# A change to a kernel

A Trainium2 kernel in raw Bass. Each change is traced through the code before it is run; then its result is given, and at the end why.

## The inputs

From the reference program:

~~~python
D_MODEL = 1024
BATCH = 1
SEQ = 256
DEPTH = 2
N_META = 16
EXPAND = 2
D_INNER = EXPAND * D_MODEL
BLOCK = 128
ROPE_THETA = 10000.0
EPS = 1e-6
NEG_INF = -1e30
MLA_HEADS = 8
MLA_Q_RANK = 384
MLA_KV_RANK = 256
MLA_NOPE = 128
MLA_ROPE = 64
MLA_QK = MLA_NOPE + MLA_ROPE
MLA_V = 128
MLA_WIDTH = MLA_HEADS * MLA_V
SWA_HEADS = 8
SWA_KV_HEADS = 2
SWA_REP = SWA_HEADS // SWA_KV_HEADS
SWA_HEAD_DIM = 128
SWA_WINDOW = 128
SWA_WIDTH = SWA_HEADS * SWA_HEAD_DIM
SWA_KV_WIDTH = SWA_KV_HEADS * SWA_HEAD_DIM
LRU_WIDTH = D_INNER
LRU_BLOCKS = 16
LRU_BLOCK_DIM = LRU_WIDTH // LRU_BLOCKS
LRU_C = 8.0
CONV_WIDTH = 4
CONV_PAD_LEFT = 2
CONV_PAD_RIGHT = 1
EVEN_SPLITS = (MLA_Q_RANK, MLA_KV_RANK, MLA_ROPE, SWA_WIDTH, SWA_KV_WIDTH, SWA_KV_WIDTH, D_INNER)
EVEN_IN = MLA_Q_RANK + MLA_KV_RANK + MLA_ROPE + SWA_WIDTH + 2 * SWA_KV_WIDTH + D_INNER
ODD_SPLITS = (LRU_WIDTH, D_INNER)
ODD_IN = LRU_WIDTH + D_INNER
N_EVEN = (DEPTH + 1) // 2
N_ODD = DEPTH // 2
CHUNK = 64
def setup_inputs(seed=0):
    out = dict(first_inputs(seed))
    for name, value in second_inputs(seed + 1).items():
        if name != "x":
            out[name + "_2"] = value
    return out
def setup_inputs(seed=0):
    import zlib
    import numpy as np
    out = dict(_drawn_inputs(seed))
    spreads = {}
    factors = {'norm_g': 7.154,
     'mla_g_q_lat': 8.0,
     'mla_g_kv_lat': 8.0,
     'mla_g_qn': 8.0,
     'mla_g_kn': 8.0,
     'swa_g_qn': 8.0,
     'swa_g_kn': 8.0,
     'swa_sink': 8.0,
     'lru_b_a': 64.0,
     'lru_b_x': 62.419,
     'lb_logits_2': 200.0,
     'hgrn_norm_2': 200.0,
     'lru_conv_b': 8.0,
     'ffn1_norm_2': 8.0,
     'ffn1_w_gate_2': 7.73,
     'ffn1_w_up_2': 7.203,
     'ffn1_w_down_2': 7.214,
     'mix_norm_2': 36.601,
     'pool_w_2': 5.001,
     'pool_scale_2': 51.553,
     'w_pool_proj_2': 4.983,
     'ffn2_norm_2': 8.0,
     'ffn2_w_gate_2': 7.696,
     'ffn2_w_up_2': 7.245,
     'ffn2_w_down_2': 7.247,
     'w_hgrn_proj_2': 3.05}
    for name, (base, spread) in spreads.items():
        noise = np.random.default_rng([zlib.crc32(name.encode()), seed]).standard_normal(out[name].shape)
        drawn = base * np.exp(spread * noise) if base else spread * noise
        out[name] = jnp.asarray(drawn.astype(out[name].dtype))
    for name, factor in factors.items():
        out[name] = (out[name] * factor).astype(out[name].dtype)
    return out
~~~

## The kernel

This version passes the check below. Parts that the changes do not touch are left out, as marked.

~~~python
from contextlib import ExitStack, contextmanager
import numpy as np
import concourse.bass as bass
from concourse import mybir
F32 = mybir.dt.float32
F32R = mybir.dt.float32r
U32 = mybir.dt.uint32
ALU = mybir.AluOpType
ACT = mybir.ActivationFunctionType
AX_X = mybir.AxisListType.X
P = 128
D = 1024
DC = D // P
N_META = 16
SEQ = 256
T1 = N_META + SEQ
T2 = SEQ
EPS = 1e-6
LAYERS = 2
NEVER = -1e30
RING = 6
RAW = 3
LEAD = 4
FIRST = 2
SLAB = 8 * P
FF = 2816 // P
FFN_SLABS = 3 * FF
HEADS = 4
HD = HEADS * T2
LEVELS = (1, 2, 4, 8, 16, 32, 64, 128)
M_F, M_I, M_Q, M_U, M_OG, M_G, M_PW, M_MIX = 0, 4, 8, 12, 16, 20, 32, 37
MIX_SLABS = M_MIX + 2 * DC
LAYER_SLABS = 2 * FFN_SLABS + MIX_SLABS + 1
# ... lines 34 to 46 stand in the diff
    return (0, 8, 20, 32)[g]
def o_gate(g):
    return (4, 12, 24, 36)[g]
def o_out(g):
    return (16, 28)[g]
O_SLABS = 56
LRU_SLABS = 8
WHOLE_SLABS = LRU_SLABS + 8
WHOLE = 4
O_RING = O_SLABS - WHOLE_SLABS
def odd_source():
    ring, lru, out = [0] * O_RING, [], []
    for g in range(GROUPS):
        for r in range(4):
            ring[o_u(g) + r] = (0, 10, 20, 34)[g] + r
            ring[o_gate(g) + r] = (4, 14, 28, 38)[g] + 3 * (r // 2) + r % 2
            if g < 2:
                ring[o_out(g) + r] = (24, 44)[g] + r
            else:
                out.append((48, 52)[g - 2] + r)
        lru += [(4, 14, 28, 38)[g] + 3 * p + 2 for p in range(2)]
    return ring, lru + out
ODD_TILES = []
for _g in range(GROUPS):
    ODD_TILES += [(4 + _r, "u", 4 * _g + _r, 0) for _r in range(4)]
    for _r in range(4):
        ODD_TILES += [(4 + (4 * (4 * _g + _r) + _q) % 3, "lru", 4 * _g + _r, _q) for _q in range(4)] + [(7, "gate", 4 * _g + _r, 0)]
def odd_place(kind, n, q=0):
    banks = [t[0] for t in ODD_TILES]
    at = [t[1:] for t in ODD_TILES].index((kind, n, q))
    older = [i for i in range(at) if banks[i] == banks[at]]
    return banks[at], ODD_TILES[older[-1]][1:] if older else None
OUT_AFTER = {1: 0, 3: 1}
NH = 8
# ... lines 81 to 103 left out
    def step(self, ins):
        self.up(ins)
        self.wait()
# ... lines 107 to 115 left out
def program(nc, stream, x0, cols, rope, mats, band, levels, inv_count, out):
    slabs = stream.shape[0]
    ncols = cols.shape[1]
    with ExitStack() as ctx:
# ... lines 120 to 123 left out
        PS = ctx.enter_context(nc.psum_tensor("PS", [P, 8, 512], F32))
# ... lines 125 to 138 left out
        C = sb("C", [P, ncols])
# ... lines 140 to 144 left out
        qscale = sb("qscale", [P, 2 * NH, 3])
        gain = sb("gain", [P, 1])
        fixed = sb("fixed", [P, 1])
        eps_col = fixed[:, 0:1]
# ... lines 149 to 169 left out
        XG, RT = part(2, 2, T1), part(2, T1)
# ... lines 171 to 175 left out
        UR = zf[:, 6:8, :]
# ... lines 177 to 217 left out
        csq_ready, css_done, croot_ready = sem("csq_ready"), sem("css_done"), sem("croot_ready")
        cf_ready, chi_ready, clo_ready = sem("cf_ready"), sem("chi_ready"), sem("clo_ready")
        usq_ready, uss_done, ums_ready, uroot_ready, uout_ready = sem("usq_ready"), sem("uss_done"), sem("ums_ready"), sem("uroot_ready"), sem("uout_ready")
        us_read, qms_ready, qroot_ready = sem("us_read"), sem("qms_ready"), sem("qroot_ready")
# ... lines 222 to 230 left out
        ksig_ready, ps_ready, ex_ready = sem("ksig_ready"), sem("ps_ready"), sem("ex_ready")
        m_ready, lv_done, a_ready = sem("m_ready"), sem("lv_done"), sem("a_ready")
        d_ready, dhi_ready, dlo_ready = sem("d_ready"), sem("dhi_ready"), sem("dlo_ready")
        phi_ready, plo_ready = sem("phi_ready"), sem("plo_ready")
        o_done, osq_ready, oss_done, odiag_ready, ospread_done, oms_ready, oroot_ready = sem("o_done"), sem("osq_ready"), sem("oss_done"), sem("odiag_ready"), sem("ospread_done"), sem("oms_ready"), sem("oroot_ready")
        hg_ready, ghi_ready, glo_ready = sem("hg_ready"), sem("ghi_ready"), sem("glo_ready")
        mf_ready, mhi_ready, mlo_ready = sem("mf_ready"), sem("mhi_ready"), sem("mlo_ready")
        sums_ready = sem("sums_ready")
        xhi_done, xlo_done, xsq_ready, xss_ready = sem("xhi_done"), sem("xlo_done"), sem("xsq_ready"), sem("xss_ready")
        xss_done, xroot_ready, rsb_ready = sem("xss_done"), sem("xroot_ready"), sem("rsb_ready")
        ga_ready, up_ready, f_out = sem("ga_ready"), sem("up_ready"), sem("f_out")
        out_ready, stored = sem("out_ready"), sem("stored")
        START2 = Slab(0, 0).at(E_SLABS + O_RING)
        TURN2, SLOT2 = START2.turn, START2.slot
        XR2 = 8
        LAYER_TURNS = LAYER_SLABS // RING
        XO = N_META
        def layer_slab(lay, k):
            return Slab(lay * LAYER_TURNS + TURN2, SLOT2).at(k)
        K_FFN = (0, FFN_SLABS + MIX_SLABS)
        K_MIX = FFN_SLABS
        def ffn_g(f):
            return 2 * f if f < 2 else 5 + 3 * (f - 2)
        def ffn_d(f):
            return 7 + 3 * (f - 1) if f else 4
        def mix_p(m):
            return M_MIX + (2 * m - 1 if m else 0)
        def mix_o(m):
            return M_MIX + min(2 * m + 2, 2 * DC - 1)
        def even(k):
            return Slab(0, 0).at(k)
        def odd(k):
            return Slab(0, 0).at(E_SLABS + k)
        def highs(s):
            return s.n + 1
# ... lines 266 to 277 stand in the diff
        def roots_before(i):
            return sum(kind in KEYS for kind, _ in UNITS[:i])
        def turns_before(i):
            return sum(kind != "mk" for kind, _ in UNITS[:i])
        block = ctx.enter_context(nc.Block())
        @block.sync
        def _(sp):
            sp.dma_start(X[:], x0).then_inc(x_loaded, 16)
            sp.dma_start(ident[:], mats[:, 2, :]).then_inc(p_loaded, 16)
            sp.dma_start(C[:], cols).then_inc(p_loaded, 16)
            for s in range(RAW):
                sp.dma_start(raw[:, s, :], stream[s]).then_inc(landed[s], 16)
            sp.dma_start(TAB[:], rope).then_inc(c_loaded, 16)
            for i, m in enumerate((swap64, swap128)):
                sp.dma_start(m, mats[:, i, :]).then_inc(c_loaded, 16)
            first = -(-(E_SLABS + O_RING) // RAW)
            for n in range(RAW, first * RAW):
                sp.wait_ge(lo_ready, n - RAW + 1)
                source = EVEN_SOURCE[n] if n < E_SLABS else E_SLABS + RING_SOURCE[n - E_SLABS] if n < E_SLABS + O_RING else n + WHOLE_SLABS
                sp.dma_start(raw[:, n % RAW, :], stream[source]).then_inc(landed[n % RAW], 16)
            with sp.Fori(first, (slabs - WHOLE_SLABS) // RAW) as turn:
                for s in range(RAW):
                    sp.wait_ge(lo_ready, turn * RAW + s - RAW + 1)
                    sp.dma_start(raw[:, s, :], stream[turn * RAW + s + WHOLE_SLABS]).then_inc(landed[s], 16)
            for n in range((slabs - WHOLE_SLABS) // RAW * RAW, slabs - WHOLE_SLABS):
                sp.wait_ge(lo_ready, n - RAW + 1)
                sp.dma_start(raw[:, n % RAW, :], stream[n + WHOLE_SLABS]).then_inc(landed[n % RAW], 16)
            for c in range(DC):
                sp.wait_ge(out_ready, c + 1)
                sp.dma_start(out[:, c, :], zf[:, c, 0:T2]).then_inc(stored, 16)
            sp.wait_ge(stored, 16 * DC)
        @block.gpsimd
        def _(pool):
            step = Count(pool, pool_step)
# ... lines 312 to 314 left out
            pool.memset(qscale[:], 1.0).then_inc(consts, 1)
# ... lines 316 to 323 left out
            pool.wait_ge(uout_ready, len(UNITS))
            pool.dma_start(MASK, band).then_inc(m_loaded, 16)
            pool.wait_ge(x_ready, 4)
            for i in range(WHOLE_SLABS):
# ... lines 328 to 331 left out
                pool.dma_start(WL[:, i % WHOLE, :], stream[E_SLABS + WHOLE_SOURCE[i]]).then_inc(whole_landed[i % WHOLE], 16)
# ... lines 333 to 365 left out
        def _(act):
# ... lines 367 to 372 left out
            def norm(v, xr, T, xo):
# ... lines 374 to 380 left out
                act.activation(warm[:, 1:2], warm[:, 0:1], ACT.Sqrt)
                act.wait_ge(ms_ready, v + 1)
                w, n = tiles(T)
                act.activation(rs[0:w, 0:n], rs[0:w, 0:n], ACT.Sqrt).then_inc(root_ready, 1)
# ... lines 385 to 388 left out
            def enter(xr, col, last=False):
# ... lines 390 to 392 left out
                def high(c):
                    act.wait_ge(x_ready, xr + c // 2 + 1)
                    act.activation(zH[:, c, 0:T2], X[:, c, XO:], ACT.Copy, scale=C[:, bass.ds(col + c, 1)]).then_inc(xhi_done, 1)
# ... lines 396 to 403 left out
            def root(e, columns=False):
                act.activation(warm[:, 1:2], warm[:, 0:1], ACT.Sqrt)
                act.wait_ge(xss_done, e + 1)
                last = act.activation(rsb, PS[:, 0, 0:T2], ACT.Sqrt, bias=eps_col, scale=1.0 / D)
                if columns:
                    last = act.activation(rsc, PS[:, 1, 0:2], ACT.Sqrt, bias=eps_col, scale=1.0 / D)
# ... lines 410 to 429 left out
            def mixer(lay, e):
# ... lines 431 to 438 left out
                def later(k):
# ... lines 440 to 446 left out
                    elif k < M_G:
                        h = k - M_OG
                        hn = lay * C_LAYER + C2 + C_HN + h
                        act.activation(heads(og, h), at, ACT.Copy, scale=C[:, hn:hn + 1])
                        last = act.activation(heads(Ee, h), at, ACT.Tanh, scale=0.5)
                    else:
                        last = act.activation(gt[:, k - M_G, :], at, ACT.Tanh, scale=0.5)
# ... lines 454 to 456 left out
                act.preload_act_table_set("natural_log_exp_and_others")
# ... lines 458 to 462 left out
                step.step(act.activation(Ee[:], Ee[:], ACT.Exp, scale=-1.0))
                act.activation(Lg[:], Ee[:], ACT.Ln, bias=1.0).then_inc(fsig_ready, 1)
# ... lines 465 to 471 left out
                for h in range(4):
                    step.up(act.activation(heads(Pf, h), heads(Lg, h), ACT.Abs, bias=lb[:, 10, lay, h:h + 1]))
                step.wait()
                step.step(act.activation(Pf[:], Pf[:], ACT.Exp, scale=-1.0))
                split(base.at(M_I + 3 + LEAD))
                act.activation(Pf[:], Pf[:], ACT.Ln, bias=1.0).then_inc(mixf_ready, 1)
                for k in range(M_Q, M_U):
                    later(k)
                def exps(j, m):
                    act.wait_ge(ps_ready, lay * 8 + j + 1)
                    ml, mr = tree(M, m)
                    if j:
                        act.wait_ge(lv_done, lay * 9 + j + 1)
                        act.activation(ml, tree(Sf, m)[0], ACT.Exp).then_inc(ex_ready, 1)
                    act.activation(mr, tree(Pf, m)[1], ACT.Exp).then_inc(ex_ready, 1)
# ... lines 487 to 489 left out
                act.activation(Kt[:], Sf[:], ACT.Exp).then_inc(ksig_ready, 1)
# ... lines 491 to 494 left out
                for t in range(2):
                    last = act.activation(V[:, t, :], PS[:, 2 + t, :], ACT.Copy, scale=rsc[:, t:t + 1])
# ... lines 497 to 507 left out
                for g in range(4):
                    ps = lay * C_LAYER + C2 + C_PS + g
                    last = act.activation(pH[:, g, :], PS[:, 6 + g // 2, (g % 2) * T2:(g % 2 + 1) * T2], ACT.Copy,
                                          scale=C[:, ps:ps + 1])
# ... lines 512 to 516 left out
                act.activation(warm[:, 1:2], warm[:, 0:1], ACT.Sqrt)
                act.wait_ge(oms_ready, lay + 1)
                act.activation(rms[:], rms[:], ACT.Sqrt).then_inc(oroot_ready, 1)
# ... lines 520 to 524 left out
                    split(base.at(mix_p(m) + LEAD))
                    if m:
                        split(base.at(mix_o(m - 1) + LEAD))
                    act.wait_ge(mf_ready, lay * DC + m + 1)
                    act.activation(hH[:, m % 2, 0:T2], hf[:, m % 2, :], ACT.Copy).then_inc(mhi_ready, 1)
                split(base.at(mix_o(DC - 1) + LEAD))
            def job(s, jobs):
                split(s.at(LEAD))
                act.wait_ge(w_used, s.n + 1)
                for j, dst, rows, width in jobs:
                    act.activation(dst, PS[0:rows, 4 + j % 4, 0:width], ACT.Copy).then_inc(job_out, 1)
            def unit_squares(i):
                kind, j = UNITS[i]
                b, pair = i % 2, slice(2 * j, 2 * j + 2)
                act.wait_ge(job_out, {"pe": 6, "sk": J_KS + 2, "sq": J_QS[2 * j + 1] + 1, "mk": J_K + 2 * j + 2, "mq": J_Q + 2 * j + 6}[kind])
                if i >= 2:
                    act.wait_ge(uss_done, i - 1)
                    if kind != "mk":
                        act.wait_ge(uout_ready, i - 1)
                if kind == "pe":
                    act.activation(SQPE[0:64], PE_[0:64], ACT.Square)
                    last = act.activation(XG[:, b, 0, :], PE_[:], ACT.Copy, scale=C[:, C_KR:C_KR + 1])
                elif kind == "mk":
                    last = act.activation(usq[b][:, 0:2, :], KN[:, pair, :], ACT.Square)
                elif kind == "mq":
                    act.activation(usq[b][:, 0:2, :], QN[:, pair, :], ACT.Square)
                    act.activation(usq[b][:, 2, :], QR[:, j, :], ACT.Square)
                    last = act.activation(XG[:, b, 0, :], QR[:, j, :], ACT.Copy, scale=C[:, C_QR:C_QR + 1])
                else:
                    src, g = (KS[:, 0:2, :], C_SK) if kind == "sk" else (QS[:, pair, :], C_SQ)
                    act.activation(usq[b][:, 0:2, :], src, ACT.Square)
                    last = act.activation(XG[:, b, :, :], src, ACT.Copy, scale=C[:, g:g + 1])
                last.then_inc(usq_ready, 1)
            def unit_root(i):
# ... lines 559 to 566 stand in the diff
                act.wait_ge(job_out, 5)
# ... lines 568 to 578 stand in the diff
                    if p in UNIT_AT:
                        unit_root(UNIT_AT.index(p))
                def swa_query(i):
                    job(even(e_qs(i)), [(J_QS[i], QS[:, i, :], P, T1)])
                    units_at(e_qs(i))
                for i in range(2):
                    job(even(E_KS + i), [(J_KS + i, KS[:, i, :], P, T1)])
                    units_at(E_KS + i)
# ... lines 587 to 598 stand in the diff
                    units_at(E_Q + i)
                for i in range(2):
                    job(even(E_V + i), [(J_V + 3 * i + t, VM[0:m, t, 512 * i:512 * i + 512], m, 512) for t, (_, m) in enumerate(ROWS)])
# ... lines 602 to 609 stand in the diff
                    b, kind = n % 2, n // NH
                    if n >= 2:
                        act.wait_ge(t_done, n - 1)
                    for t, (_, m) in enumerate(ROWS):
                        act.wait_ge(nb_ready, 3 * n + t + 1)
                        act.activation(SB[b][0:m, t, 0:T1], PS[0:m, t, 0:T1], ACT.Exp, bias=stat[0:m, b, 1, t:t + 1],
                                       scale=qscale[0:m, n, t:t + 1], accum_out=stat[0:m, b, 2, t:t + 1]).then_inc(e_done, 1)
                    if kind:
                        act.activation(stat[0:96, b, 3, :], stat[0:96, b, 1, :], ACT.Exp,
                                       bias=C[0:96, C_SINK + n - NH:C_SINK + n - NH + 1]).then_inc(sink_done, 1)
                def gate(n):
                    act.wait_ge(w_used, even(E_G + n).n + 1)
                    act.activation(G[:, n, :], PS[:, 7, 0:T1], ACT.Tanh, scale=0.5).then_inc(ga_tanh, 1)
                def take_pt(n):
                    b = n % 2
                    act.wait_ge(t_done, n + 1)
                    if n >= 2:
                        act.wait_ge(pv_done, n - 1)
                    act.activation(PT[b][0:96, 0:2, :], PS[0:96, 3:5, 0:T1], ACT.Copy)
                    act.activation(PT[b][0:80, 2, :], PS[0:80, 5, 0:T1], ACT.Copy).then_inc(pt_ready, 1)
                def high(n):
                    act.wait_ge(y_ready, n + 1)
                    if n == NH:
                        act.wait_ge(w_used, even(E_G + 15).n + 1)
                    act.activation(YH[:, y_slot(n), :], G[:, n, :], ACT.Copy).then_inc(yhi_ready, 1)
                for n in range(2 * NH):
                    split(even(E_G + n + LEAD))
                    exps(n)
                    if n == 3:
                        act.wait_ge(m_loaded, 16)
                        for t in range(3):
                            act.activation(maskR[t], MASK[:, t, :], ACT.Copy)
                        act.activation(identR, ident[:], ACT.Copy).then_inc(mr_ready, 1)
                    gate(n)
# ... lines 644 to 646 left out
                for k in range(16):
                    split(even(E_O + k + LEAD))
                    if k < NH:
                        high(NH + k)
                    if k == 1:
                        act.wait_ge(sp_d, 1)
                        act.activation(sp[:, 1], sp[:, 0], ACT.Exp, scale=-1.0).then_inc(sp_a, 1)
                        act.wait_ge(lb_d, 1)
                        act.activation(lb[:, 1], lb[:, 0], ACT.Exp).then_inc(lb_a, 1)
                    if k == 3:
                        act.wait_ge(lb_d, 2)
                        act.activation(lb[:, 7], lb[:, 5], ACT.Ln).then_inc(lb_a, 1)
                        act.activation(lb[:, 8], lb[:, 6], ACT.Ln).then_inc(lb_a, 1)
            def odd_layer():
                def tap(g, r):
# ... lines 662 to 668 left out
                    act.activation(XC[:, g % 2, r, :], PS[:, odd_bank("u", n), 0:T1], ACT.Identity, scale=C[:, w:w + 1],
                                   bias=C[:, C_CB + n:C_CB + n + 1]).then_inc(tap_done, 1)
                def gates(g, r):
# ... lines 672 to 674 left out
                    for q in range(4):
                        act.wait_ge(lru_done, 4 * n + q + 1)
                        d = q // 2
                        bias = (C_BX if q % 2 else C_BA) + 16 * d + n
                        dst = (LI if q % 2 else LW)[:, g % 2, 2 * r + d, :]
                        act.activation(dst, PS[:, odd_bank("lru", n, q), 0:T1], ACT.Tanh, scale=0.5,
                                       bias=C[:, bias:bias + 1]).then_inc(lru_out, 1)
                def output_gate(g, r):
# ... lines 683 to 688 left out
                    act.activation(GS[:, r, :], PS[:, odd_bank("gate", n), 0:T2], ACT.Tanh, scale=0.5).then_inc(gs_ready, 1)
                def decay(g, r):
                    k = 4 * g + r
                    act.wait_ge(lru_out, 4 * k + 4)
                    for d in range(2):
                        n = 16 * d + k
                        last = act.activation(LA[:, g % 2, 2 * r + d, :], LW[:, g % 2, 2 * r + d, :], ACT.Exp, scale=sp[:, 1, n:n + 1],
                                              bias=sp[:, 1, n:n + 1])
                    last.then_inc(la_ready, 1)
                def tau(g, r):
                    k = 4 * g + r
                    act.wait_ge(la_ready, k + 1)
                    for d in range(2):
                        n = 16 * d + k
                        lw = LW[:, g % 2, 2 * r + d, :]
                        last = act.activation(lw, lw, ACT.Tanh, scale=sp[:, 3, n:n + 1], bias=sp[:, 3, n:n + 1])
                    last.then_inc(tau_ready, 1)
                def roots(g):
                    act.wait_ge(tau_ready, 4 * g + 4)
                    if g < LAST:
                        act.activation(LW[:, g % 2], LW[:, g % 2], ACT.Sqrt, scale=0.25).then_inc(sw_ready, 1)
                    else:
                        for r in range(4):
                            lw = LW[:, g % 2, 2 * r:2 * r + 2, :]
                            act.activation(lw, lw, ACT.Sqrt, scale=0.25).then_inc(sw_ready, 1)
# ... lines 714 to 771 left out
        def _(dve):
# ... lines 773 to 777 left out
            def norm(v, xr, T, xo, col):
# ... lines 779 to 782 left out
                step.step(dve.reciprocal(rs[0:w, 0:n], rs[0:w, 0:n]))
# ... lines 784 to 798 left out
            def residual(n, s, scale, j):
# ... lines 800 to 806 left out
                dve.scalar_tensor_tensor(xs, PS[:, j, :].rearrange("p (c t) -> p c t", c=2), scale, xs,
# ... lines 808 to 816 left out
            def enter(e, n, s, scale, col):
# ... lines 818 to 821 left out
                residual(n, s, scale, 0)
                residual(n, s, scale, 1)
                low(0)
                low(1)
                residual(n, s, scale, 2)
                low(2)
                low(3)
                residual(n, s, scale, 3)
# ... lines 830 to 834 left out
            def root(e, columns=False):
                dve.wait_ge(xroot_ready, e + 1)
                if columns:
                    dve.reciprocal(rsc, rsc)
                dve.reciprocal(rsb, rsb).then_inc(rsb_ready, 1)
# ... lines 840 to 864 left out
            def mixer(lay, e, col):
# ... lines 866 to 959 left out
                step.step(dve.reciprocal(rms[:], rms[:]))
# ... lines 961 to 989 left out
                step.up(dve.tensor_tensor(lb[:, 0, 0], LB[:, 0], lb[:, 11, 0], ALU.subtract))
                dve.tensor_tensor(lb[:, 0, 1], LB[:, 1], lb[:, 11, 0], ALU.subtract).then_inc(lb_d, 1)
            def middle_parts():
                dve.wait_ge(sp_a, 1)
                step.step(dve.tensor_scalar(sp[:, 2], sp[:, 1], 2.0, None, ALU.add))
                step.step(dve.reciprocal(sp[:, 2], sp[:, 2]))
                step.step(dve.tensor_tensor(sp[:, 1], sp[:, 1], sp[:, 2], ALU.mult))
                step.step(dve.tensor_tensor(sp[:, 2], sp[:, 1], sp[:, 1], ALU.mult))
                step.step(dve.tensor_scalar(sp[:, 3], sp[:, 2], 1.0 / 17, None, ALU.mult))
                for odd_n in (15, 13, 11, 9, 7, 5, 3):
                    step.step(dve.scalar_tensor_tensor(sp[:, 3], sp[:, 3], 1.0 / odd_n, sp[:, 2], ALU.add, ALU.mult))
                step.step(dve.scalar_tensor_tensor(sp[:, 3], sp[:, 3], 1.0, sp[:, 1], ALU.add, ALU.mult))
                step.step(dve.tensor_scalar(sp[:, 3], sp[:, 3], 4.0, None, ALU.mult))
                step.step(dve.tensor_scalar(sp[:, 2], lam, -2.0, 0.0, ALU.mult, ALU.max))
                step.step(dve.tensor_tensor(sp[:, 3], sp[:, 3], sp[:, 2], ALU.add))
                step.up(dve.tensor_scalar(sp[:, 1], sp[:, 3], -2.0, None, ALU.mult))
                dve.wait_ge(lb_a, 1)
                step.step(dve.tensor_tensor(lb[:, 2, 0], lb[:, 1, 0], lb[:, 1, 1], ALU.add))
                step.step(dve.reciprocal(lb[:, 2, 1], lb[:, 2, 0]))
                step.up(dve.tensor_tensor(lb[:, 3, 0], lb[:, 1, 0], lb[:, 2, 1], ALU.mult))
                step.step(dve.tensor_tensor(lb[:, 3, 1], lb[:, 1, 1], lb[:, 2, 1], ALU.mult))
                step.step(dve.tensor_tensor(lb[:, 2, 0], lb[:, 3, 0], lb[:, 3, 1], ALU.add))
                step.up(dve.tensor_tensor(lb[:, 4, 0], lb[:, 3, 0], lb[:, 3, 0], ALU.subtract))
                step.step(dve.tensor_tensor(lb[:, 4, 1], lb[:, 2, 0], lb[:, 3, 0], ALU.subtract))
                step.step(dve.tensor_scalar(lb[:, 9], lb[:, 4], -1.0, 1.0, ALU.mult, ALU.add))
                step.up(dve.tensor_scalar(lb[:, 5], lb[:, 4], 1e-18, None, ALU.max))
                dve.tensor_scalar(lb[:, 6], lb[:, 9], 1e-18, None, ALU.max).then_inc(lb_d, 1)
                step.up(dve.tensor_scalar(lb[:, 2], lb[:, 4], 0.0, NEVER, ALU.is_le, ALU.mult))
                step.step(dve.tensor_scalar(lb[:, 3], lb[:, 9], 0.0, NEVER, ALU.is_le, ALU.mult))
            def last_parts():
                dve.wait_ge(lb_a, 3)
                step.up(dve.tensor_tensor(lb[:, 7], lb[:, 7], lb[:, 2], ALU.add))
                step.step(dve.tensor_tensor(lb[:, 8], lb[:, 8], lb[:, 3], ALU.add))
                step.step(dve.tensor_tensor(lb[:, 10], lb[:, 8], lb[:, 7], ALU.subtract))
# ... lines 1024 to 1029 stand in the diff
                def unit(i):
                    kind, j = UNITS[i]
                    b = i % 2
                    dve.wait_ge(uss_done, i + 1)
                    if kind in KEYS:
                        if kind == "mk":
                            dve.scalar_tensor_tensor(RT[:], PS[:, 0:2, 0:T1], 1.0 / 192, SQPE[:, None, :].to_broadcast([P, 2, T1]),
                                                     ALU.mult, ALU.add).then_inc(ums_ready, 1)
                        else:
                            dve.wait_ge(cf_ready, 5)
                            dve.tensor_scalar(RT[:], PS[:, 0:2, 0:T1], 1.0 / 128, EPS, ALU.mult, ALU.add).then_inc(ums_ready, 1)
                    elif kind == "pe":
                        step.step(dve.tensor_scalar(SQPE[:], PS[:, 0, 0:T1], 1.0 / 192, EPS, ALU.mult, ALU.add))
                    else:
                        n = 2 * j if kind == "mq" else NH + 2 * j
                        dve.tensor_copy(qscale[0:96, n:n + 2, 0:2], PS[0:96, 0:2, 0:2])
                        dve.tensor_copy(qscale[0:80, n:n + 2, 2:3], PS[0:80, 0:2, 2:3])
                    if kind in ("pe", "mq"):
                        dve.tensor_tensor(ROT[b][:, 0, :], PS[:, 2, 0:T1], TAB[:, 1, :], ALU.mult).then_inc(us_read, 1)
                        step.up(dve.tensor_tensor(XG[:, b, 0, :], XG[:, b, 0, :], TAB[:, 0, :], ALU.mult))
                    elif kind != "mk":
                        dve.tensor_tensor(ROT[b], PS[:, 2:4, 0:T1], TAB[:, 3:4, :].to_broadcast([P, 2, T1]), ALU.mult).then_inc(us_read, 1)
                        step.up(dve.tensor_tensor(XG[:, b], XG[:, b], TAB[:, 2:3, :].to_broadcast([P, 2, T1]), ALU.mult))
                def finish(i):
                    kind, j = UNITS[i]
# ... lines 1055 to 1060 stand in the diff
                        last = dve.tensor_tensor(KR[64:128, 2 * j + 1, :], PER[64:128, :], UR[64:128, 1, :], ALU.mult)
                    else:
                        step.wait()
                        dve.wait_ge(us_read, turns_before(i) + 1)
                        if kind in ("pe", "mq"):
                            last = dve.tensor_tensor(PER[:] if kind == "pe" else QR[:, j, :], ROT[b][:, 0, :], XG[:, b, 0, :], ALU.add)
                        elif kind == "sq":
                            last = dve.tensor_tensor(QS[:, pair, :], ROT[b], XG[:, b], ALU.add)
                        else:
                            step.step(dve.tensor_tensor(ROT[b], ROT[b], XG[:, b], ALU.add))
                            last = dve.tensor_tensor(KS[:], ROT[b], UR, ALU.mult)
                    last.then_inc(uout_ready, 1)
                def units_at(p):
                    if p - 1 in UNIT_AT:
                        finish(UNIT_AT.index(p - 1))
                    if p in UNIT_AT:
                        unit(UNIT_AT.index(p))
                for i in range(E_KS):
                    split(even(i + LEAD))
                step.up(dve.tensor_tensor(gain[:], C[:, C_QN:C_QN + 1], C[:, C_KN:C_KN + 1], ALU.mult))
                split(even(E_KS + LEAD))
                c_scale()
                dve.wait_ge(c_loaded, 16 * 3)
                dve.wait_ge(consts, 4)
                for p in range(E_KS + 1, E_VS):
                    split(even(p + LEAD))
                    units_at(p)
                    if p == E_KS + 2:
                        for c in range(5):
# ... lines 1090 to 1100 stand in the diff
                step.step(dve.tensor_scalar(nq[:], qscale[:, NH:], -1.0, None, ALU.mult))
                def shift(n):
                    b, kind, h = n % 2, n // NH, n % NH
                    for t, (_, m) in enumerate(ROWS):
                        dve.wait_ge(s_done, 3 * n + t + 1)
                        top = stat[0:m, b, 0, t:t + 1]
                        step.step(dve.tensor_reduce(top, PS[0:m, t, 0:T1], AX_X, ALU.max))
                        if kind:
                            last = dve.scalar_tensor_tensor(stat[0:m, b, 1, t:t + 1], top, nq[0:m, h, t:t + 1], nsink[0:m, h:h + 1],
                                                            ALU.mult, ALU.min)
                        else:
                            last = dve.scalar_tensor_tensor(stat[0:m, b, 1, t:t + 1], top, -1.0, qscale[0:m, n, t:t + 1], ALU.mult, ALU.mult)
                        last.then_inc(nb_ready, 1)
                def normalize(n):
                    b, kind, h = n % 2, n // NH, n % NH
                    dve.wait_ge(e_done, 3 * n + 3)
                    if kind:
                        dve.wait_ge(sink_done, h + 1)
                        step.step(dve.tensor_tensor(stat[0:96, b, 2, :], stat[0:96, b, 2, :], stat[0:96, b, 3, :], ALU.add))
                    step.up(dve.reciprocal(stat[0:96, b, 0, 0:2], stat[0:96, b, 2, 0:2]))
                    step.step(dve.reciprocal(stat[0:80, b, 0, 2:3], stat[0:80, b, 2, 2:3]))
                    for t, (_, m) in enumerate(ROWS):
                        last = dve.tensor_scalar(SB[b][0:m, t, 0:T1], SB[b][0:m, t, 0:T1], stat[0:m, b, 0, t:t + 1], None, ALU.mult)
                    last.then_inc(p_ready, 1)
                def gate(n):
                    dve.wait_ge(ga_tanh, n + 1)
                    dve.scalar_tensor_tensor(G[:, n, :], G[:, n, :], 1.0, PS[:, 7, 0:T1], ALU.add, ALU.mult).then_inc(gate_ready, 1)
                def gated(n):
                    dve.wait_ge(pv_done, n + 1)
                    dve.wait_ge(gate_ready, n + 1)
                    dve.scalar_tensor_tensor(G[:, n, :], PS[:, 6, 0:T1], 0.5, G[:, n, :], ALU.mult, ALU.mult).then_inc(y_ready, 1)
                def low(n):
                    dve.wait_ge(yhi_ready, n + 1)
                    dve.tensor_tensor(YL[:, y_slot(n), :], G[:, n, :], f32(YH[:, y_slot(n), :]), ALU.subtract).then_inc(ylo_ready, 1)
                for n in range(2 * NH):
                    shift(n)
                    split(even(E_G + n + LEAD))
# ... lines 1138 to 1144 left out
                for k in range(16):
                    split(even(E_O + k + LEAD))
# ... lines 1147 to 1154 left out
                for c in range(0, DC, 2):
                    if c < DC - 2:
                        dve.wait_ge(sums_ready, c // 2 + 1)
                    else:
                        dve.wait_ge(w_used, even(E_SLABS - 1).n + 1)
# ... lines 1160 to 1251 left out
        def _(pe):
# ... lines 1253 to 1301 left out
            def even_layer():
# ... lines 1303 to 1309 left out
                def unit(i):
                    kind, j = UNITS[i]
                    b = i % 2
                    if i and UNITS[i - 1][0] == "mk":
                        pe.wait_ge(ums_ready, roots_before(i))
                    elif i:
                        pe.wait_ge(us_read, turns_before(i))
                    pe.wait_ge(usq_ready, i + 1)
                    if kind in ("mq", "sq"):
                        for a in range(2):
                            for t, (m0, m) in enumerate(ROWS):
                                to = PS[0:m, a, t:t + 1]
                                pe.matmul(to, usq[b][:, a, m0:m0 + m], ones[:, 0:1], start=True, stop=(kind == "sq"))
                                if kind == "mq":
                                    pe.matmul(to, usq[b][:, 2, m0:m0 + m], halves[:, a:a + 1], start=False, stop=True)
                    elif kind in KEYS:
                        for a in range(2):
                            last = pe.matmul(PS[:, a, 0:T1], ones[:], usq[b][:, a, :], start=True, stop=True)
                    else:
                        pe.matmul(PS[:, 0, 0:T1], ones[:], SQPE[:], start=True, stop=True)
                    if kind in ("pe", "mq"):
                        last = pe.matmul(PS[:, 2, 0:T1], swap64, XG[:, b, 0, :], start=True, stop=True)
                    elif kind != "mk":
                        for a in range(2):
                            last = pe.matmul(PS[:, 2 + a, 0:T1], swap128, XG[:, b, a, :], start=True, stop=True)
                    last.then_inc(uss_done, 1)
                def units_at(p):
                    if p in UNIT_AT:
                        unit(UNIT_AT.index(p))
                for i in range(2):
                    from_z(even(E_KS + i), job(J_KS + i), None, T1)
                    if i == 0:
                        pe.wait_ge(c_loaded, 16 * 3)
                        pe.wait_ge(croot_ready, 1)
                    units_at(E_KS + i)
# ... lines 1345 to 1351 stand in the diff
                    s = even(E_K + i)
                    pe.wait_ge(lo_ready, s.n + 1)
                    for a in range(4):
                        to = job(J_K + 4 * i + a)
                        for k in range(2):
# ... lines 1357 to 1363 stand in the diff
                    pe.wait_ge(lo_ready, s.n + 1)
                    for a in range(2):
                        to = job(J_Q + 2 * i + a)
                        for k in range(3):
                            last = mm3(to, s, 3 * a + k, cH[:, k, :], cL[:, k, :], k == 0, k == 2)
                    last.then_inc(w_used, 1)
                    units_at(E_Q + i)
                for i in range(2):
                    s = even(E_V + i)
                    pe.wait_ge(lo_ready, s.n + 1)
                    for t, (m0, m) in enumerate(ROWS):
                        to = job(J_V + 3 * i + t, m, 512)
                        for k in range(2):
                            last = rows3(to, (cH, cL), 3 + k, m0, m, s, k * 512, 512, k == 0, k == 1)
                    last.then_inc(w_used, 1)
                    units_at(E_V + i)
                for i in range(2):
                    s = even(E_VS + i)
                    pe.wait_ge(lo_ready, s.n + 1)
                    for t, (m0, m) in enumerate(ROWS):
                        to = job(J_VS + t, m, 256)
                        for c in range(4):
                            last = rows3(to, (zH, zL), 4 * i + c, m0, m, s, c * 256, 256, i == 0 and c == 0, i == 1 and c == 3)
                    last.then_inc(w_used, 1)
                pe.wait_ge(uout_ready, len(UNITS))
                pe.wait_ge(job_out, J_END)
                def scores(n):
                    kind, h = n // NH, n % NH
                    if n == NH:
                        pe.wait_ge(mr_ready, 1)
                    for t, (m0, m) in enumerate(ROWS):
                        if n:
                            pe.wait_ge(e_done, 3 * (n - 1) + t + 1)
                        to = PS[0:m, t, 0:T1]
# ... lines 1398 to 1422 left out
                for n in range(2 * NH):
# ... lines 1424 to 1427 left out
                    from_z(even(E_G + n), PS[:, 7, 0:T1], None, T1)
                    turned(n)
                for k in range(16):
                    s = even(E_O + k)
# ... lines 1432 to 1664 left out
def _first_slabs(a):
    w = a["even_w_in"][0]
    kpe = w[:, 640:704]
    out = list(_tiles(w[:, 0:640])) + list(_tiles(np.concatenate([kpe, kpe], 1)))
    out += list(_tiles(w[:, 1728:1984])) + list(_tiles(w[:, 704:1728])) + list(_side_by_side(w[:, 1984:2240], 4))
# ... lines 1670 to 1677 left out
    out += list(_tiles(w[:, 2240:4288])) + list(_rows(a["even_w_out"][0]))
    assert len(out) == E_SLABS
# ... lines 1680 to 1682 left out
    out += list(w[0:4])
    for g in range(GROUPS):
# ... lines 1685 to 1687 left out
        if g < LAST:
            out += list(w[4 * g + 4:4 * g + 8])
        if g in OUT_AFTER:
            out += list(wo[4 * OUT_AFTER[g]:4 * OUT_AFTER[g] + 4])
    return out + list(wo[8:16])
# ... lines 1693 to 1698 left out
def _layer_slabs(a, l):
# ... lines 1700 to 1702 left out
    out += list(t[8:12]) + list(_side_by_side(w[:, 1536:2048], 2)) + list(t[4:8]) + list(t[0:4]) + list(t[16:32])
    out.append(_filled(list(a["pool_w_2"][l])))
    out += list(t[32:36])
    pp, hp = a["w_pool_proj_2"][l].reshape(4, P, DC, P), a["w_hgrn_proj_2"][l].reshape(4, P, DC, P)
    mix = [_filled(list(pp[:, :, m]) + list(hp[:, :, m])) for m in range(DC)]
# ... lines 1708 to 1729 left out
def _constants():
# ... lines 1731 to 1745 left out
    bias = np.where(seen, 0.0, NEVER).astype(np.float32)
    band = np.zeros((P, 3, T1), np.float32)
    for t, (m0, m) in enumerate(ROWS):
        band[0:m, t] = bias[m0:m0 + m]
# ... lines 1750 to 1757 left out
def kernel(**inputs):
# ... lines 1759 to 1762 left out
    assert len(slabs) == E_SLABS + O_SLABS
    for l in range(LAYERS):
        slabs += _layer_slabs(a, l)
    while len(slabs) % RAW or len(slabs) < E_SLABS + O_SLABS + LAYERS * LAYER_SLABS + LEAD:
# ... lines 1767 to 1778 left out
~~~

## The check

Each version is built for the chip and then run in the instruction-level simulator with its race detector on. The run must end, and the outputs must be finite and agree with the reference within bounds. A version can fail by a data race, a semaphore race, a deadlock, NaN or inf, wrong values, a read of memory that it has not written, or a refusal by the build. The simulator fills memory that was never written with NaN and refuses most reads of bytes that still belong to an earlier tile.

## Change 1, to the kernel above

~~~diff
--- before.py
+++ after.py
@@ -34,13 +34,13 @@
 POOL_PAD = 16
 MIX_TILES = 28
 EARLY = 5
-E_C, E_PE, E_KS, E_K, E_Q, E_V, E_VS, E_G, E_O = 0, 5, 6, 10, 18, 24, 26, 28, 44
+E_C, E_PE, E_KS, E_K, E_Q, E_V, E_VS, E_G, E_O = 0, 5, 6, 12, 18, 24, 26, 28, 44
 E_SLABS = E_O + 16
 def e_qs(i):
-    return 8 + i if i < 2 else 10 + i
+    return 8 + i if i < 4 else 10 + i
 Q_ORDER = (4, 5, 0, 1, 2, 3)
 def even_source():
-    return list(range(10)) + [24, 25] + list(range(10, 16)) + [18 + i for i in Q_ORDER] + [26, 27, 16, 17] + list(range(E_G, E_SLABS))
+    return list(range(12)) + [24, 25] + list(range(12, 16)) + [18 + i for i in Q_ORDER] + [26, 27, 16, 17] + list(range(E_G, E_SLABS))
 GROUPS = 4
 LAST = GROUPS - 1
 def o_u(g):
@@ -266,12 +266,12 @@
         RING_SOURCE, WHOLE_SOURCE = odd_source()
         def odd_bank(kind, n, q=0):
             return odd_place(kind, n, q)[0]
-        J_KS, J_K, J_Q, J_V, J_VS, J_END = 6, 10, 24, 36, 42, 45
-        J_QS = (8, 9) + tuple(range(18, 24))
+        J_KS, J_K, J_Q, J_V, J_VS, J_END = 6, 12, 24, 36, 42, 45
+        J_QS = (8, 9, 10, 11, 20, 21, 22, 23)
         EVEN_SOURCE = even_source()
-        UNITS = [("pe", 0), ("sk", 0), ("sq", 0), ("mk", 0), ("mk", 1), ("mk", 2), ("sq", 1), ("mk", 3), ("sq", 2), ("sq", 3)]
-        UNITS += [("mq", j) for j in range(4)]
-        UNIT_AT = (7, 9, 11, 12, 13, 14, 15, 16, 17, 19, 21, 22, 23, 24)
+        UNITS = [("pe", 0), ("sk", 0), ("sq", 0), ("sq", 1), ("mk", 0), ("mk", 1), ("sq", 2), ("mk", 2), ("sq", 3)]
+        UNITS += [("mq", 0), ("mk", 3), ("mq", 1), ("mq", 2), ("mq", 3)]
+        UNIT_AT = (7, 9, 11, 13, 14, 16, 17, 18, 19, 21, 22, 23, 24, 25)
         KEYS = ("sk", "mk")
         def y_slot(n):
             return (n + NH) % (2 * NH)
@@ -559,8 +559,7 @@
                 if UNITS[i][0] in KEYS:
                     k = roots_before(i)
                     act.wait_ge(ums_ready, k + 1)
-                    step.step(act.activation(UR, RT[:], ACT.Ln))
-                    act.activation(UR, UR, ACT.Exp, scale=-0.5).then_inc(uroot_ready, 1)
+                    act.activation(UR, RT[:], ACT.Sqrt).then_inc(uroot_ready, 1)
             def even_layer():
                 for i in range(5):
                     job(even(i), [(i, cf[:, i, :], P, T1)])
@@ -568,11 +567,9 @@
                 for c in range(5):
                     act.activation(csq[:, c, :], cf[:, c, :], ACT.Square).then_inc(csq_ready, 1)
                 job(even(E_PE), [(5, PE_[:], P, T1)])
-                act.preload_act_table_set("natural_log_exp_and_others")
                 act.wait_ge(css_done, 2)
-                act.activation(RT[:, 0, :], PS[:, 0, 0:T1], ACT.Ln, bias=eps_col, scale=1.0 / 384)
-                step.step(act.activation(RT[:, 1, :], PS[:, 1, 0:T1], ACT.Ln, bias=eps_col, scale=1.0 / 256))
-                act.activation(RT[:], RT[:], ACT.Exp, scale=-0.5).then_inc(croot_ready, 1)
+                act.activation(RT[:, 0, :], PS[:, 0, 0:T1], ACT.Sqrt, bias=eps_col, scale=1.0 / 384)
+                act.activation(RT[:, 1, :], PS[:, 1, 0:T1], ACT.Sqrt, bias=eps_col, scale=1.0 / 256).then_inc(croot_ready, 1)
                 def units_at(p):
                     if p + 1 in UNIT_AT:
                         unit_squares(UNIT_AT.index(p + 1))
@@ -587,12 +584,12 @@
                 for c in range(5):
                     act.wait_ge(cf_ready, c + 1)
                     act.activation(cH[:, c, :], cf[:, c, :], ACT.Copy).then_inc(chi_ready, 1)
-                for i in range(2):
+                for i in range(4):
                     swa_query(i)
                 for i in range(2):
                     job(even(E_K + i), [(J_K + a, KN[:, a, :], P, T1) for a in range(4 * i, 4 * i + 4)])
                     units_at(E_K + i)
-                for i in range(2, 8):
+                for i in range(4, 8):
                     swa_query(i)
                 for i, q in enumerate(Q_ORDER):
                     job(even(E_Q + i), [(J_Q + 2 * i + a, QN[:, 2 * q + a, :] if q < 4 else QR[:, 2 * q + a - 8, :], P, T1) for a in range(2)])
@@ -602,8 +599,7 @@
                     units_at(E_V + i)
                 split(even(E_VS + LEAD))
                 act.wait_ge(qms_ready, 1)
-                step.step(act.activation(qscale[:], qscale[:], ACT.Ln))
-                act.activation(qscale[:], qscale[:], ACT.Exp, scale=-0.5).then_inc(qroot_ready, 1)
+                act.activation(qscale[:], qscale[:], ACT.Sqrt).then_inc(qroot_ready, 1)
                 job(even(E_VS + 1), [(J_VS + t, VS[0:m, t, :], m, 256) for t, (_, m) in enumerate(ROWS)])
                 act.preload_act_table_set("exp_and_others")
                 def exps(n):
@@ -1024,6 +1020,7 @@
             def even_layer():
                 def c_scale():
                     dve.wait_ge(croot_ready, 1)
+                    step.step(dve.reciprocal(RT[:], RT[:]))
                     for c in range(5):
                         dve.scalar_tensor_tensor(cf[:, c, :], cf[:, c, :], C[:, C_CN + c:C_CN + c + 1], RT[:, c // 3, :],
                                                  ALU.mult, ALU.mult).then_inc(cf_ready, 1)
@@ -1055,6 +1052,7 @@
                     b, pair = i % 2, slice(2 * j, 2 * j + 2)
                     if kind in KEYS:
                         dve.wait_ge(uroot_ready, roots_before(i) + 1)
+                        step.step(dve.reciprocal(UR, UR))
                     if kind == "mk":
                         dve.scalar_tensor_tensor(KN[:, pair, :], KN[:, pair, :], gain[:], UR, ALU.mult, ALU.mult)
                         dve.tensor_tensor(KR[0:64, 2 * j, :], PER[0:64, :], UR[0:64, 0, :], ALU.mult)
@@ -1090,11 +1088,13 @@
                             dve.wait_ge(chi_ready, c + 1)
                             dve.tensor_tensor(cL[:, c, :], cf[:, c, :], f32(cH[:, c, :]), ALU.subtract).then_inc(clo_ready, 1)
                 split(even(E_VS + LEAD))
+                units_at(E_VS)
                 dve.wait_ge(uout_ready, len(UNITS))
                 step.up(dve.tensor_scalar(qscale[:, 0:NH], qscale[:, 0:NH], 1.0 / 192, EPS, ALU.mult, ALU.add))
                 dve.tensor_scalar(qscale[:, NH:], qscale[:, NH:], 1.0 / 128, EPS, ALU.mult, ALU.add).then_inc(qms_ready, 1)
                 split(even(E_VS + 1 + LEAD))
                 dve.wait_ge(qroot_ready, 1)
+                step.step(dve.reciprocal(qscale[:], qscale[:]))
                 step.up(dve.tensor_scalar(nsink[:], C[:, C_SINK:C_SINK + NH], -1.0, None, ALU.mult))
                 step.up(dve.tensor_scalar(qscale[:, 0:NH], qscale[:, 0:NH], QK_SCALE[0], None, ALU.mult))
                 step.step(dve.tensor_scalar(qscale[:, NH:], qscale[:, NH:], QK_SCALE[1], None, ALU.mult))
@@ -1345,7 +1345,7 @@
                 def swa_query(i):
                     from_z(even(e_qs(i)), job(J_QS[i]), None, T1)
                     units_at(e_qs(i))
-                for i in range(2):
+                for i in range(4):
                     swa_query(i)
                 pe.wait_ge(clo_ready, 5)
                 for i in range(2):
@@ -1357,7 +1357,7 @@
                             last = mm3(to, s, 2 * a + k, cH[:, 3 + k, :], cL[:, 3 + k, :], k == 0, k == 1)
                     last.then_inc(w_used, 1)
                     units_at(E_K + i)
-                for i in range(2, 8):
+                for i in range(4, 8):
                     swa_query(i)
                 for i in range(6):
                     s = even(E_Q + i)
~~~

### Trace

1. The diff, hunk by hunk.
- Slab map: `E_K` becomes 12, `e_qs` and `even_source` move two SWA query slabs ahead of the K slabs.
- Job map: `J_K = 12` and `J_QS` change, as do the order of `UNITS` and `UNIT_AT`, which now ends at 25.
- Act `unit_root`: one Sqrt from `RT` to `UR`. The `csq` root becomes two Sqrt into `RT`, and the preload goes.
- Act and PE loops: `range(4)`, K, then `range(4, 8)`.
- Act `qscale`: Sqrt in place.
- DVE: reciprocals of `RT`, `UR` and `qscale`, plus a `units_at(E_VS)`.

2. Slab positions. KS is 6, 7; `e_qs(0..3)` is 8..11; K is 12, 13; `e_qs(4..7)` is 14..17; Q is 18..23; V is 24, 25; VS is 26, 27. Is any position missed or doubled? None is. `even_source` gives positions 12, 13 to source 24, 25 (K), positions 14..17 to sources 12..15 (the last four query tiles), 24, 25 to sources 26, 27, and 26, 27 to 16, 17. `_first_slabs` lists ten early tiles' worth before K in the same numbering: KS at 6, 7 and queries at 8..15. The map holds.

3. Job numbers in issue order: KS 6, 7; QS 8..11; K 12..19; QS 20..23; Q 24..35. They are consecutive, so bank `4 + j % 4` rotates properly: job 11 uses bank 7, job 12 uses bank 4, job 19 uses bank 7, job 20 uses bank 4. Act issues its copies in that same order, so a `job_out` count names the right job.

4. Do the `unit_squares` thresholds come due in time? Unit i is squared on Act at `UNIT_AT[i] - 1`, after that slab's job.
- sq0 at 10 needs 10, and 11 jobs are issued.
- sq1 at 12 needs `J_QS[3]+1` = 12, issued.
- mk0 at 13 needs 14, and mk1 at 15 needs 16; all of 20 are issued.
- sq2 at 16 needs 22; jobs 20, 21 and 22 are issued by slab 16.
- mk2 at 17 needs 18. sq3 at 18 needs 24, issued at 17.
- mq0 at 20 needs 30; slab 20 supplies 28 and 29, giving exactly 30. QR comes first by `Q_ORDER`, so `QR[:, 0]` and `QN[:, 0:2]` are there.
- mk3 at 21 needs 20. mq1 at 22 needs 32, mq2 at 23 needs 34, mq3 at 24 needs 36; slabs 21, 22 and 23 supply these.
Nothing waits on a job that Act has not yet issued.

5. Can the `uout_ready` waits cycle? DVE at p does `finish` of the unit at p-1, then `unit` of p.
- First trips: sk at 8 and sq0 at 10 wait only on units already turned.
- Middle: sq2 (i=6) on Act at 16 needs `uout_ready` 5, that is unit 4 (mk0, at 14), finished by DVE at 15 after `uroot_ready` 2, which Act gave at 14.
- sq3 (i=8) on Act at 18 needs 7, unit 6 (sq2, at 17), finished by DVE at 18. DVE first runs `split(even(22))`; Act's `job` at 18 already ran its own split for 22. `finish(6)` then needs only `us_read` and step.
- mq2 (i=12) on Act at 23 needs 11, unit 10 (mk3), whose root Act issued at 22 and DVE finishes at 23.
- mq3 (i=13) on Act at 24 needs 12, unit 11, finished by DVE at 24.
In each case the awaited engine depends on an earlier Act instruction, so no cycle forms.

6. Root waits: at p=22 Act squares mq1, then waits `ums_ready` 5. mq1 needs `uout_ready` 10, given by `finish(9)` on DVE at 22, before `unit(10)`. `unit(10)` needs `uss_done` 11, and PE unit 10 needs `usq_ready` 11 from Act at 21. That closes. At 16 and 18 the same chain holds with mk1 and mk2.

7. The last unit. mq3 sits at 25. PE calls `units_at(E_V + i)`, reaching 25. DVE's loop `range(E_KS + 1, E_VS)` ends at 25 and issues `unit(13)` only. Does `finish(13)` ever run? The added `units_at(E_VS)` calls it, since 25 is in `UNIT_AT`, and 26 is not, so nothing else starts. `uout_ready` reaches 14 before DVE waits for 14. Act at 26 waits `qms_ready`, which depends on PE's unit at 25, issued before the VS slabs.

8. PSUM banks 0..3. PE before unit i waits `ums_ready` after an mk, else `us_read`.
- i=6 after mk1 waits `ums_ready` 3; banks 2 and 3 were last read by sq1 (i=3), and PE at i=4 waited `us_read` 4.
- i=8 after mk2 waits 4; sq2's read was waited for at i=7 (`us_read` 5).
- i=11 after mk3 waits 5; mq0's read of bank 2 was waited for at i=10 (`us_read` 7).
No bank is overwritten with a read outstanding. The Trainium skill makes bank collisions an error, and these counts keep PE and DVE apart.

9. `RT` and `UR`. Act's Sqrt writes `UR` after `ums_ready`. DVE waits `uroot_ready`, takes `reciprocal(UR, UR)` under `step.step`, and then reads. Could Act's next root overwrite a `UR` still being read? The next root waits for an `ums_ready` issued on DVE after the previous `finish`; the Trainium skill says VectorE's queue is strict FIFO and drains between ops. In the mk units `RT` is rewritten by DVE only after it waited for `uroot_ready`. The first rewrite by a unit, in sk, follows `cf_ready` 5.

10. The low-rank root. Two Sqrt writes to `RT` carry one increment, on the second; ScalarE's queue is strict FIFO, and the printed `root(columns)` uses this form. PE waits `croot_ready` before units reuse banks 0 and 1. DVE's stepped reciprocal covers both halves before `cf` is scaled. No same-engine read-after-write remains on Act.

11. Values. 1/sqrt(x + eps) equals exp(-0.5 ln(x + eps)). The `qscale` cells not filled hold 1.0 from the memset, so Sqrt and reciprocal stay finite: `NH:` gives about 1/128 + eps. The stepped reciprocal precedes both scale multiplies. Sqrt is reached elsewhere by plain activation without a preload, and `exp_and_others` is preloaded before the scores.

12. Lifetimes. `UR` and `RT` now live to slab 23, and `QS[:, 2:4]` is written at 10, 11 instead of 12, 13. Aliases of `QS`, `VM` or `QN` with these would matter; the allocation lines are left out, and no printed line shows an overlap. Operands are full-partition SBUF, legal for both engines.

13. Weighing. The counts, banks and slab map all close. The riskiest new access is DVE's in-place reciprocal of `UR` beside Act's next root, closed by `ums_ready` issued after `finish`. The late `finish(13)` is closed by `units_at(E_VS)`. The remaining doubt is an unseen alias. The forecast is a pass.

Verdict before the run: it passes the check (chance of passing: 85 in 100).

### Result

The version passed the check. It also gave the right result on a Trainium2 chip.

## Why change 1 passed

A near version deadlocked:

~~~text
DeadlockException: Deadlock detected!
simulate(): machine quiescent with 14 timeline(s) still parked — deadlock:
  The program has branches, so an instruction said to be still to come may never run.
  Core 0: DVE is stuck at I-2969 (TensorScalarPtr, kernel.py:1092): uout_ready (Sem147) is 13 and must be >= 14. Everything found on this core that adds to it has run; DVE I-2960 (TensorTensor, kernel.py:1064) is the last in program order.
  Core 0: PL is stuck at I-332 (DMACopy, kernel.py:325): uout_ready (Sem147) is 13 and must be >= 14. Everything found on this core t
~~~

From that version to this one:

~~~diff
--- before.py
+++ after.py
@@ -1089,4 +1089,5 @@
                             dve.tensor_tensor(cL[:, c, :], cf[:, c, :], f32(cH[:, c, :]), ALU.subtract).then_inc(clo_ready, 1)
                 split(even(E_VS + LEAD))
+                units_at(E_VS)
                 dve.wait_ge(uout_ready, len(UNITS))
                 step.up(dve.tensor_scalar(qscale[:, 0:NH], qscale[:, 0:NH], 1.0 / 192, EPS, ALU.mult, ALU.add))
~~~

The place most easily broken is the tail of DVE's unit pipeline. DVE's `units_at(p)` finishes a unit one position after it starts it. The old `UNIT_AT` ended at 24, so the loop `for p in range(E_KS + 1, E_VS)`, whose last p is 25, still ran the last `finish`. The new table ends at 25, so the loop only starts `unit(13)`. The added `units_at(E_VS)` calls with p = 26, finds 25 in `UNIT_AT` and runs `finish(13)`, the fourteenth increment of `uout_ready`.

The near version lacks exactly that line. Its message shows `uout_ready (Sem147) is 13 and must be >= 14`, with everything found that adds to it already run. DVE is stuck at I-2969, the `qscale` `tensor_scalar` after `dve.wait_ge(uout_ready, len(UNITS))`. Pool is stuck at I-332, a DMACopy with the same wait, which matches the load of `MASK`.

The deciding rule comes from the code and the message: a wait for `len(UNITS)` needs one `finish` per unit. Elsewhere the order holds: each job threshold is met by copies that Act has already issued, `ums_ready` and `us_read` guard the PSUM banks, and the DVE reciprocals replace the inverse that the Exp with `scale=-0.5` gave.

The trace in hindsight. The forecast was right. Step 7 decided it: it found that `range(E_KS + 1, E_VS)` ends at 25 and that only `units_at(E_VS)` runs `finish(13)`. Step 2 is false in "ten early tiles' worth before K": `_first_slabs` puts 5 + 1 + 2 + 8 = 16 tiles and then the side-by-side slabs at 16 and 17 before Q, while K's sources are 24 and 25. Its slab map is right all the same. The thresholds, semaphore counts and bank waits of steps 4 to 9 recount correctly. Step 12 rested on left-out allocation lines. Its "Operands are full-partition SBUF" is false for the two low-rank Sqrt, which read `PS[:, 0, 0:T1]` and `PS[:, 1, 0:T1]` in PSUM; ScalarE may read PSUM, and the Ln that they replace read the same places. The simulator pass shows no harmful alias in that run, and the chip result was right; other timings are not run.

To carry over. When a change moves the last entry of a pipeline whose finishing stage runs one position later, check that the finishing loop reaches that entry plus one before any wait for the full count.
